# A change to a kernel

A Trainium2 kernel in raw Bass. Each change is traced through the code before it is run; then its result is given, and at the end why.

## The inputs

From the reference program:

~~~python
D_MODEL = 1024
BATCH = 1
SEQ = 1024
DEPTH = 1
CHUNK = 64
CONV_WIDTH = D_MODEL
CONV_GROUPS = 16
CONV_K = 3
LRU_WIDTH = D_MODEL
LRU_HEADS = 16
LRU_HEAD_DIM = LRU_WIDTH // LRU_HEADS
LRU_CONV_K = 4
LRU_C = 8.0
D_FF = ((-(-8 * D_MODEL // 3)) + 255) // 256 * 256
RMS_EPS = 1e-6
IN_WIDTHS = (CONV_WIDTH, CONV_WIDTH, CONV_WIDTH, LRU_WIDTH, LRU_WIDTH, D_MODEL, D_MODEL)
IN_TOTAL = sum(IN_WIDTHS)
SPLIT_POINTS = tuple(int(v) for v in np.cumsum(IN_WIDTHS)[:-1])
D_MIX = 2 * D_MODEL
SSD_WIDTH = D_MIX // 2
SSD_HEAD_DIM = 64
SSD_HEADS = SSD_WIDTH // SSD_HEAD_DIM
SSD_GROUPS = 2
SSD_STATE = 128
SSD_CONV = 4
SSD_XBC = SSD_WIDTH + 2 * SSD_GROUPS * SSD_STATE
ML_WIDTH = D_MIX - SSD_WIDTH
ML_HEADS = 8
ML_HEAD_DIM = ML_WIDTH // ML_HEADS
ML_CONV = 4
IN_COLS = (SSD_WIDTH + SSD_XBC + SSD_HEADS) + (4 * ML_WIDTH + 2 * ML_HEADS)
MOE_GROUPS = 4
EXPERTS_PER_GROUP = 8
N_EXPERTS = MOE_GROUPS * EXPERTS_PER_GROUP
TOP_K = 2
D_EXPERT = D_MODEL // 2
EPS = 1e-6
def setup_inputs(seed=0):
    out = dict(first_inputs(seed))
    for name, value in second_inputs(seed + 1).items():
        if name != "x":
            out[name + "_2"] = value
    return out
def setup_inputs(seed=0):
    import zlib
    import numpy as np
    out = dict(_drawn_inputs(seed))
    spreads = {}
    factors = {'lru_ba': 8.0,
     'lru_bx': 6.587,
     'gate_bias': 4.955,
     'ml_conv_b_2': 4.792,
     'ml_i_bias_2': 64.0,
     'ml_norm_w_2': 3.8,
     'router_g_b_2': 11.458,
     'router_e_b_2': 12.808,
     'norm_f_w_2': 8.193,
     'ssd_conv_b_2': 3.663,
     'ssd_norm_w_2': 4.361,
     'norm2_w_2': 3.383}
    for name, (base, spread) in spreads.items():
        noise = np.random.default_rng([zlib.crc32(name.encode()), seed]).standard_normal(out[name].shape)
        drawn = base * np.exp(spread * noise) if base else spread * noise
        out[name] = __import__('jax').numpy.asarray(drawn.astype(out[name].dtype))
    for name, factor in factors.items():
        out[name] = (out[name] * factor).astype(out[name].dtype)
    return out
~~~

## The kernel

This version passes the check below. Parts that the changes do not touch are left out, as marked.

~~~python
from contextlib import ExitStack
import concourse.bass as bass
from concourse import mybir
F32 = mybir.dt.float32
F32R = mybir.dt.float32r
I32 = mybir.dt.int32
U32 = mybir.dt.uint32
ACT = mybir.ActivationFunctionType
ALU = mybir.AluOpType
AX = mybir.AxisListType.X
P = 128
EPS = 1e-6
USED = []
def wait(eng, sem, value):
    if isinstance(value, int) and value <= 0:
        return
    eng.wait_ge(sem, value)
def steps(eng, n, body, end=None):
# ... lines 19 to 23 left out
    def __init__(self, eng, sem, per=0):
        self.eng, self.sem, self.per, self.base, self.n = eng, sem, per, 0, 0
# ... lines 26 to 30 left out
    def wait(self):
        self.eng.wait_ge(self.sem, self.base + self.n)
# ... lines 33 to 42 left out
    def sb(self, name, shape, dt=F32):
        return self.ctx.enter_context(self.nc.sbuf_tensor(name, shape, dt))
    def ps(self, name, shape, dt=F32):
        return self.ctx.enter_context(self.nc.psum_tensor(name, shape, dt))
    def sem(self, name):
        s = self.nc.alloc_semaphore(name)
        USED.append(s)
        return s
    def sems(self, name, n):
        return [self.sem(f"{name}{i}") for i in range(n)]
def recycle_semaphores(nc):
    nc.clear_and_free_semaphores(list(USED))
    nc.all_engine_barrier()
    USED.clear()
def f32(ap):
    return ap.bitcast(F32)
# ... lines 59 to 69 left out
def norm_parts(nc, c, tag, x_tm, gain_row, out_hl, x_dram=None, x_out=None, row_gain=None, rows_out=None, x_ready=None,
               turned=None):
# ... lines 72 to 89 left out
    s_x = c.sems(f"{tag}_x_loaded", tiles if x_dram is not None else 0)
# ... lines 91 to 99 left out
    s_hi = c.sem(f"{tag}_high")
    s_lo = c.sem(f"{tag}_low")
# ... lines 102 to 209 left out
def norm_transpose(nc, tag, x_tm, gain_row, out_hl, x_dram=None, x_out=None, row_gain=None):
# ... lines 211 to 256 left out
def mm3(nc, out, w_hl, x_hl, first, last):
    nc.tensor.matmul(out, w_hl[0], x_hl[0], start=first, stop=False)
    nc.tensor.matmul(out, w_hl[0], x_hl[1], start=False, stop=False)
    return nc.tensor.matmul(out, w_hl[1], x_hl[0], start=False, stop=last)
def first_mixers(nc, A, h_hl, scr):
    S, D = A.x.shape[1], A.x.shape[2]
    KT, FT, HALF = D // P, D // P, S // 2
# ... lines 264 to 270 left out
    with ExitStack() as ctx:
        c = Core(nc, ctx)
        stage = c.sb("m1_stage", [P, 3, KT, P])
        w_hl = [c.sb(f"m1_w_hl{s}", [P, 2, KT, P], F32R) for s in range(3)]
# ... lines 275 to 296 left out
        loaded = c.sems("m1_w_loaded", 3)
        s_hi, s_lo, s_mm = c.sem("m1_w_high"), c.sem("m1_w_low"), c.sem("m1_products")
# ... lines 299 to 309 left out
        w_v = A.w_in[0].rearrange("(k p) (j f m) -> p k j f m", p=P, m=P, f=FT)
# ... lines 311 to 517 left out
def merge_mixers(nc, A, scr, hl):
    S, D = A.x.shape[1], A.x.shape[2]
    KT, HALF = D // P, S // 2
    with ExitStack() as ctx:
# ... lines 522 to 527 left out
        stage = c.sb("mg_stage", [P, 2, KT, P])
        w_hl = [c.sb(f"mg_w_hl{s}", [P, 2, KT, P], F32R) for s in range(2)]
# ... lines 530 to 532 left out
        s_mm, s_read, s_sum, s_mh, s_ml = (c.sem("mg_products"), c.sem("mg_gated"), c.sem("mg_summed"),
                                                  c.sem("mg_high"), c.sem("mg_low"))
        block = ctx.enter_context(nc.Block(no_gpsimd_drain=True))
        w_v = [w[0].rearrange("(k p) (m n) -> p k m n", p=P, n=P) for w in (A.w_out_a, A.w_out_b)]
# ... lines 537 to 627 left out
def add_product(nc, tag, x_tm, hl, w_v, x_dram=None, norm=None):
    tiles, D = x_tm.shape[1], x_tm.shape[2]
    HALF, K = D // 2, hl.shape[2]
    NB, NS = 4, 4
    with ExitStack() as ctx:
        c = Core(nc, ctx)
        stage = c.sb(f"{tag}_stage", [P, NS, HALF])
        w_hl = [c.sb(f"{tag}_w_hl{h}", [P, 2, K, HALF], F32R) for h in range(2)]
        ps = [c.ps(f"{tag}_ps{b}", [P, HALF]) for b in range(NB)]
        s_w, s_x = c.sems(f"{tag}_w_loaded", NS), c.sem(f"{tag}_x_loaded")
        s_hi, s_lo, s_mm, s_add = c.sem(f"{tag}_w_high"), c.sem(f"{tag}_w_low"), c.sem(f"{tag}_products"), c.sem(f"{tag}_added")
# ... lines 639 to 711 left out
def feed_forward(nc, A, x_tm, hl):
    tiles, D = x_tm.shape[1], x_tm.shape[2]
    S = tiles * P
    KT, HALF = D // P, 512
# ... lines 716 to 718 left out
    NB = 4
    with ExitStack() as ctx:
# ... lines 721 to 730 left out
        s_hi, s_lo = c.sems("ff_w_high", 3), c.sems("ff_w_low", 3)
# ... lines 732 to 735 left out
        w_v = [w[0].rearrange("(k p) (f m) -> p k f m", p=P, m=P) for w in (A.w_ffn_gate, A.w_ffn_up)]
# ... lines 737 to 845 left out
def narrow_rows(nc, ps, w_hl, hl):
    KT, HALF = hl.shape[2], ps.shape[2]
# ... lines 848 to 855 left out
        last = nc.tensor.transpose(ps[:, t], rows[:, t * P:(t + 1) * P], ident[0:n, 0:n])
    return last
SSD_HEADS, SSD_GROUPS, ML_HEADS = 16, 2, 8
class Over:
    def __init__(self, nc, at, end):
        self.nc, self.at, self.end = nc, at, end
    def take(self, name, shape, dt=F32):
        n = 4
        for s in shape[1:]:
            n *= s
        t = self.nc.alloc_sbuf_tensor_at(name, shape, dt, offset=self.at)
        self.at += -(-n // 32) * 32
        assert self.at <= self.end, name
        return t
def projections(nc, A, x_tm, at, hl, scr):
    KT, S = hl.shape[2], hl.shape[3]
    T, D, HALF = S // P, KT * P, 512
    NB, NS, NH = 4, 4, 4
# ... lines 874 to 883 left out
    K = 4
# ... lines 885 to 890 left out
    with ExitStack() as ctx:
# ... lines 892 to 898 left out
        stage = c.sb("pj_stage", [P, NS, HALF])
        out = c.sb("pj_out", [P, NB, HALF])
        at_w = nc.sbuf_base
        w_hl = [c.sb(f"pj_w_hl{h}", [P, 2, KT, HALF], F32R) for h in range(2)]
        gone = Over(nc, at_w, nc.sbuf_base)
        s_w, s_ost = c.sems("pj_w_loaded", NS), c.sems("pj_out_stored", NB)
        s_hi, s_lo, s_mm, s_out = c.sem("pj_w_high"), c.sem("pj_w_low"), c.sem("pj_products"), c.sem("pj_out_ready")
# ... lines 906 to 914 left out
        c_w, c_st = c.sems("pc_w_loaded", 2), c.sems("pc_stored", 2)
# ... lines 916 to 918 left out
        upper, cum_rows = gone.take("gv_upper", [P, P]), gone.take("gv_cum_rows", [HS, S])
        neg_g, g_r = gone.take("gv_neg_g", [HM, S]), gone.take("gv_g", [HM, S])
        ps_cum = ps[0:HS, 1:3].rearrange("p a n -> p (a n)")
        s_up, s_pcum, s_cum, s_cumst = (c.sem(f"gv_{n}") for n in ("ones_set", "cum_summed", "cum_ready", "cum_stored"))
        gates = gone.take("gv_gates", [P, T, NG])
        bias, alog = gone.take("gv_bias", [P, NG]), gone.take("gv_alog", [P, HS])
        sgn = gone.take("gv_x", [P, T, HS + HM])
        t1, t2, t3, t4 = (gone.take(f"gv_t{n}", [P, T, HS + HM]) for n in range(4))
        ident = gone.take("gv_ident", [P, P])
        rows, ones = gone.take("gv_rows", [HM, 2, S]), gone.take("gv_ones", [HM, P])
        b_r, u_r = gone.take("gv_b", [HM, S]), gone.take("gv_u", [HM, S])
        m0 = gone.take("gv_m0", [HM, T + 1])
        e_in, e_out = gone.take("gv_e_in", [HM, 3, S]), gone.take("gv_e_out", [HM, 3, S])
# ... lines 932 to 935 left out
        s_gm, s_gr, s_gt = c.sem("pg_products"), c.sem("pg_rows_copied"), c.sem("pg_turned")
        s_in, s_id, s_ch, s_abs, s_e = (c.sem(f"gv_{n}") for n in ("loaded", "consts", "dve_chain", "abs_ready", "exp"))
# ... lines 938 to 943 stand in the diff
            for n in range(NH * KT):
                h, k = divmod(n, KT)
                wait(sp, s_lo, n - NS + 1)
                sp.dma_start(stage[:, n % NS], row_w[h][:, k]).then_inc(s_w[n % NS], 16)
# ... lines 948 to 960 left out
            sp.wait_ge(s_mm, NH * T)
            for row, off in ((A.ssd_dt_bias_2[0], 0), (A.ml_i_bias_2[0], HS), (A.ml_f_bias_2[0], HS + HM)):
                n = row.shape[0]
                sp.dma_start(bias[:, off:off + n], row.rearrange("(a n) -> a n", a=1).broadcast_to([P, n])).then_inc(s_in, 16)
            sp.dma_start(alog[:], A.ssd_a_log_2[0].rearrange("(a n) -> a n", a=1).broadcast_to([P, HS])).then_inc(s_in, 16)
# ... lines 966 to 971 stand in the diff
            on_pool(pool)
            stores(pool)
            for g in range(NH * T):
                h, t = divmod(g, T)
# ... lines 976 to 982 left out
            pool.wait_ge(s_mm, NH * T)
# ... lines 984 to 993 left out
            for f in range(NCOL):
                if f == 12:
                    pool.wait_ge(s_cum, 2)
                    pool.wait_ge(s_er, 1)
                    for n, src in ((0, neg_g[:]), (1, e_out[:, 0])):
                        pool.dma_start(scr.rows[:, n].rearrange("t h n -> h t n"),
                                       src.rearrange("h (t n) -> h t n", n=P)).then_inc(s_cumst, 16)
                    pool.dma_start(scr.cum.rearrange("t h n -> h t n"),
                                   cum_rows[:].rearrange("h (t n) -> h t n", n=P)).then_inc(s_cumst, 16)
# ... lines 1003 to 1007 left out
            for b in range(NB):
                pool.wait_ge(s_ost[b], 16 * (NH * T // NB))
            for b in range(2):
                pool.wait_ge(c_st[b], 16 * (NCOL // 2))
            pool.wait_ge(s_cumst, 48)
        @block.scalar
        def _(act):
            def w_high(n):
# ... lines 1016 to 1023 stand in the diff
                    act.wait_ge(s_ost[g % NB], 16 * (g // NB))
                nc.scalar.activation(out[:, g % NB], ps[:, g % NB], ACT.Copy if g < 2 * T else ACT.Silu).then_inc(s_out, 1)
            def c_high(f):
# ... lines 1027 to 1029 left out
                nc.scalar.activation(cw_hl[b][:, 0], cstage[:, b], ACT.Copy).then_inc(c_hi, 1)
            def free_result(f):
                b = f % 2
                if f < 2:
                    act.wait_ge(s_ost[2 * b], 16 * (NH * T // NB))
                    act.wait_ge(s_ost[2 * b + 1], 16 * (NH * T // NB))
                else:
                    act.wait_ge(c_st[b], 16 * (f // 2))
            def read(f):
# ... lines 1039 to 1041 left out
                if f < NCV:
                    wait(act, c_conv, f - 1)
                    nc.scalar.activation(xb[b][:, K - 1:], pair, ACT.Copy).then_inc(c_read, 1)
# ... lines 1045 to 1070 left out
            for n in range(3):
                w_high(KT + n)
            for g in range(2, NH * T):
                h, t = divmod(g, T)
                if h + 1 < NH and not (h == 0 and t < 3):
                    w_high(KT * (h + 1) + t)
                row_out(g)
                if g == 3 * T:
                    act.wait_ge(s_gin, 32)
                    nc.scalar.activation(g_hl[:, 0], gstage[:], ACT.Copy).then_inc(s_gh, 1)
# ... lines 1081 to 1083 left out
            for f in range(1, NCOL):
# ... lines 1085 to 1088 left out
                    silu(f - 2)
                if f == 2:
                    act.wait_ge(s_abs, 1)
# ... lines 1092 to 1097 stand in the diff
            read(NCOL - 1)
        @block.vector
        def _(dve):
            v, ch = nc.vector, Chain(dve, s_ch)
            conv = Chain(dve, c_dv, K - 1)
# ... lines 1103 to 1109 stand in the diff
                v.tensor_tensor(cw_hl[b][:, 1], cstage[:, b], f32(cw_hl[b][:, 0]), ALU.subtract).then_inc(c_lo, 1)
            def work(f):
                b = f % 2
# ... lines 1113 to 1122 left out
            wide = lambda ap: ap.unsqueeze(1).to_broadcast([P, T, ap.shape[1]])
# ... lines 1124 to 1126 left out
            def gate_sizes():
                dve.wait_ge(s_in, 64)
# ... lines 1129 to 1142 left out
            def gate_maxima(tiles):
                for k in tiles:
                    cut = slice(k * P, (k + 1) * P)
# ... lines 1146 to 1151 left out
                    ch.inc(v.scalar_tensor_tensor(e_in[:, 1, cut], b_r[:, cut], -1.0, g_r[:, cut], ALU.mult, ALU.subtract))
                    ch.link(v.tensor_scalar(e_in[:, 2, cut], u_r[:, cut], g_r[:, last], None, ALU.subtract))
            norm_x(dve, 0)
            for t in range(T):
# ... lines 1156 to 1161 left out
                if t < KT // 2:
                    w_low(2 * t)
                    w_low(2 * t + 1)
# ... lines 1165 to 1167 left out
            for n in range(KT, NH * KT):
                w_low(n)
            dve.wait_ge(s_gh, 1)
            v.tensor_tensor(g_hl[:, 1], gstage[:], f32(g_hl[:, 0]), ALU.subtract).then_inc(s_gl, 1)
# ... lines 1172 to 1174 left out
            dve.wait_ge(c_zero, 2)
            for f in range(1, NCOL):
# ... lines 1177 to 1182 stand in the diff
                    dve.wait_ge(s_id, 4)
                    gate_sizes()
# ... lines 1185 to 1205 left out
        def _(pe):
            def product(g):
# ... lines 1208 to 1212 left out
                for k in range(KT):
                    if t == 0:
                        pe.wait_ge(s_lo, h * KT + k + 1)
                    last = mm3(nc, ps[:, g % NB], (hl[:, 0, k, tok], hl[:, 1, k, tok]),
                               (w_hl[h % 2][:, 0, k], w_hl[h % 2][:, 1, k]), k == 0, k == KT - 1)
                last.then_inc(s_mm, 1)
# ... lines 1219 to 1236 left out
            for f in range(NCOL):
                column(f)
                if f == 0:
                    pe.wait_ge(s_gl, 1)
                    pe.wait_ge(s_out, NH * T)
# ... lines 1242 to 1246 left out
                elif f == 5:
                    pe.wait_ge(s_gate, 1)
                    for k in range(T):
                        cut = slice(k * P, (k + 1) * P)
                        nc.tensor.transpose(ps_r[:, 0, cut], gates[:, k, HS:HS + HM], ident[:])
                        last = nc.tensor.transpose(ps_r[:, 1, cut], t4[:, k, HS:], ident[:])
# ... lines 1253 to 1259 left out
                elif f == 10:
                    pe.wait_ge(s_er, 1)
                    for k in range(T):
                        cut = slice(k * P, (k + 1) * P)
                        for n in range(4):
# ... lines 1265 to 1303 stand in the diff
        (d_xdt, d_xdec, d_cb, d_m, d_y1, d_yb, d_y, d_st, d_ch, d_rs, d_n, d_yt, d_yl, d_add) = (
            c.sem(f"sd_dve_{n}") for n in ("xdt", "xdec", "cb", "m", "y1", "psB_read", "y", "state", "chain", "rstd", "normed",
                                           "yt", "low", "added"))
        (g_x, g_l, g_st) = (c.sem(f"sd_pool_{n}") for n in ("x", "causal", "state"))
# ... lines 1308 to 1315 stand in the diff
            return 5 * k + (6 if k + 1 < NC else 3) + j
        @block.sync
        def _(sp):
            def chunk_loads(k):
                if k >= 2:
# ... lines 1321 to 1327 stand in the diff
                    sp.wait_ge(d_y, k - 1)
                sp.dma_start(z[:, k % 2], scr.z[k]).then_inc(s_z[k % 2], 16)
# ... lines 1330 to 1341 stand in the diff
        def _(pool):
            nc.gpsimd.memset(upper[:], 1.0).then_inc(s_c0, 1)
            nc.gpsimd.memset(ident[:], 0.0).then_inc(s_c0, 1)
            nc.gpsimd.memset(after[:], 1.0).then_inc(s_c0, 1)
            nc.gpsimd.memset(neg[:], 0.0).then_inc(s_c0, 1)
            nc.gpsimd.memset(ones[:], 1.0).then_inc(s_c1, 1)
            nc.gpsimd.memset(eps[:], EPS).then_inc(s_c1, 1)
            pool.wait_ge(s_c0, 4)
            nc.gpsimd.affine_select(out=upper[:], in_=upper[:], compare_op=ALU.is_ge, fill=0.0, base=0, pattern=[[1, P]],
                                    channel_multiplier=-1).then_inc(s_c1, 1)
            nc.gpsimd.affine_select(out=neg[:], in_=neg[:], compare_op=ALU.is_ge, fill=-1e30, base=0, pattern=[[1, P]],
                                    channel_multiplier=-1).then_inc(s_c1, 1)
            nc.gpsimd.affine_select(out=after[:], in_=after[:], compare_op=ALU.is_gt, fill=0.0, base=0, pattern=[[-1, P]],
# ... lines 1355 to 1374 stand in the diff
                    pool.wait_ge(p_inter, k)
                    pool.wait_ge(d_st, k)
# ... lines 1377 to 1382 left out
        def _(act):
            def front(k):
# ... lines 1385 to 1387 left out
                for j in range(2):
                    n = front_use(k, j)
                    act.wait_ge(p_A, n + 1)
                    nc.scalar.activation(x_r[:, j * 512:(j + 1) * 512], psA[:, n % 2], ACT.Copy).then_inc(a_A, 1)
                n = front_use(k, 2)
                act.wait_ge(p_A, n + 1)
# ... lines 1394 to 1407 stand in the diff
            nc.scalar.activation(e3[:], sums, ACT.Exp).then_inc(a_e, 1)
            front(0)
# ... lines 1410 to 1417 stand in the diff
                    decay(k + 1, 0)
                act.wait_ge(d_y, k + 1)
                for g in range(G):
                    cut = slice(g * GW, (g + 1) * GW)
                    nc.scalar.activation(sq[:, cut], y[:, cut], ACT.Square, accum_out=ssq[:, g:g + 1]).then_inc(a_sq, 1)
                act.wait_ge(a_sq, G * (k + 1))
                wait(act, d_rs, k)
# ... lines 1425 to 1433 stand in the diff
        @block.vector
        def _(dve):
            v, ch = nc.vector, Chain(dve, d_ch)
            both = lambda ps: ps[:].rearrange("p a (h d) -> p (a h) d", d=HD)
            def inputs(k):
                dve.wait_ge(a_A, 3 * k + 2)
                wait(dve, p_in, k)
                v.tensor_tensor(heads(xdt[:]), heads(x_r[:]), per_head(scr.dt[:, k]), ALU.mult).then_inc(d_xdt, 1)
                dve.wait_ge(d_xdt, k + 1)
                wait(dve, p_state, k)
                v.tensor_tensor(heads(xdec[:]), heads(xdt[:]), per_head(e3[:, 1, k]), ALU.mult).then_inc(d_xdec, 1)
# ... lines 1445 to 1447 left out
                dve.wait_ge(d_cb, k + 1)
            def matrices(k, g):
# ... lines 1450 to 1460 stand in the diff
                for h in range(2):
# ... lines 1462 to 1476 stand in the diff
                    dve.wait_ge(p_A, result_use(k - 1, 1) + 1)
                    v.tensor_tensor(heads(y[:]), both(psC), per_head(e3[:, 0, k]), ALU.mult).then_inc(d_y1, 1)
# ... lines 1479 to 1486 left out
                ch.link(v.tensor_tensor(y[:], y[:], xd[:], ALU.add))
# ... lines 1488 to 1502 left out
                for g in range(G):
                    cut = slice(g * GW, (g + 1) * GW)
# ... lines 1505 to 1515 stand in the diff
                    dve.wait_ge(p_A, n + 1)
                    v.tensor_tensor(yt[:, 4 * j:4 * j + 4], quad(n), norm[:, 4 * j:4 * j + 4].unsqueeze(2).to_broadcast([P, 4, P]),
                                    ALU.mult).then_inc(d_yt, 1)
                dve.wait_ge(a_yh, k + 1)
                v.tensor_tensor(yh[:, 1], yt[:], f32(yh[:, 0]), ALU.subtract).then_inc(d_yl, 1)
            add(NC - 1)
        @block.tensor
        def _(pe):
# ... lines 1524 to 1530 left out
            def take(n):
                if n >= 2:
                    pe.wait_ge(*readers[n - 2])
            def front(k):
                b = k % 2
                pe.wait_ge(s_xbc[b], 16 * (k // 2 + 1))
                for j in range(2):
                    n = front_use(k, j)
                    take(n)
                    for t in range(4):
                        last = nc.tensor.transpose(quad(n)[:, t], xbc[:, b, 4 * j + t], ident[:])
                    last.then_inc(p_A, 1)
                n = front_use(k, 2)
                take(n)
                for g in range(G):
                    last = nc.tensor.transpose(psA[:, n % 2, g * P:(g + 1) * P], xbc[:, b, XT + g], ident[:])
                last.then_inc(p_A, 1)
            def c_times_b(k):
                b = k % 2
                wait(pe, d_yb, k)
                for g in range(G):
                    last = mm(cbt[:, g], xbc[:, b, XT + g], xbc[:, b, XT + G + g], start=True, stop=True)
                last.then_inc(p_cb, 1)
# ... lines 1554 to 1565 stand in the diff
                pe.wait_ge(d_n, G * (k + 1))
                for j in range(2):
                    n = result_use(k, j)
                    take(n)
# ... lines 1570 to 1572 left out
            pe.wait_ge(s_c1, 6)
# ... lines 1574 to 1578 left out
            for k in range(NC):
                b = k % 2
                if k:
                    pe.wait_ge(d_st, k)
                    for g in range(G):
                        last = mm(psC[:, g], xbc[:, b, XT + G + g], state[:, g * GW:(g + 1) * GW], start=True, stop=True)
                    last.then_inc(p_inter, 1)
                pe.wait_ge(d_xdt, k + 1)
                for h in range(H):
                    if h % HG == 0:
                        pe.wait_ge(d_m, G * k + h // HG + 1)
# ... lines 1590 to 1605 left out
def mlstm_chunks(nc, A, x_tm, hl, scr):
    NC, H, D = scr.T, ML_HEADS, P
    SCALE = float(D) ** -0.5
    W, KT = H * D, hl.shape[2]
    V1 = D + 1
    TRIPLES = [(0, 3), (3, 6), (6, 8)]
    NJ, QH, HALF, NS = len(TRIPLES), 4, 512, 4
    NE, NGR = A.router_e_w_2.shape[2], A.router_g_w_2.shape[2]
    NL = NE + NGR
    with ExitStack() as ctx:
        c = Core(nc, ctx)
        neg, ident, last_row, eps = c.sb("ml_neg", [P, P]), c.sb("ml_ident", [P, P]), c.sb("ml_last_row", [P, P]), c.sb("ml_eps", [P, 1])
# ... lines 1618 to 1623 left out
        yh = c.sb("ml_y_hl", [P, 2, H, P], F32R)
# ... lines 1625 to 1630 left out
        xn, hrow, stage = later[:, 0], later[:, 1], later[:].rearrange("p a (b n) -> p (a b) n", n=HALF)
# ... lines 1632 to 1642 left out
        (s_c0, s_c1, s_ones, s_par, s_gr) = (c.sem(f"ml_{n}") for n in ("const_steps", "consts", "ones", "params", "gain_rows_loaded"))
        s_qk, s_v, s_rows = (c.sems(f"ml_{n}_loaded", 2) for n in ("qk", "v", "rows_g"))
        s_o, s_inter = c.sem("ml_o_loaded"), c.sem("ml_rows_inter_loaded")
        s_w, s_whi, s_wlo, s_wlp = c.sems("w1_w_loaded", NS), c.sem("w1_w_high"), c.sem("w1_w_low"), c.sem("w1_w_low_by_pool")
# ... lines 1647 to 1656 left out
        w_v = A.w_out_2[0].rearrange("(k p) n -> p k n", p=P)[:, KT:]
        NW = 2 * KT
# ... lines 1659 to 1758 left out
        def _(act):
# ... lines 1760 to 1764 left out
            def w_high(n):
                h, k = divmod(n, KT)
                act.wait_ge(s_w[n % NS], 16 * (n // NS + 1))
                nc.scalar.activation(hl[:, 0, k, h * HALF:(h + 1) * HALF], stage[:, n % NS], ACT.Copy).then_inc(s_whi, 1)
# ... lines 1769 to 1818 left out
        def _(dve):
# ... lines 1820 to 1859 left out
            def score(k, g):
                hs = slice(g * QH, (g + 1) * QH)
# ... lines 1862 to 1865 left out
            def key(k, g):
                hs = slice(g * QH, (g + 1) * QH)
# ... lines 1868 to 1877 left out
            def w_low(n):
                h, k = divmod(n, KT)
                cut = slice(h * HALF, (h + 1) * HALF)
                dve.wait_ge(s_whi, n + 1)
                v.tensor_tensor(hl[:, 1, k, cut], stage[:, n % NS], f32(hl[:, 0, k, cut]), ALU.subtract).then_inc(s_wlo, 1)
            def add(k, h):
                dve.wait_ge(p_w1, 2 * k + h + 1)
                dst = x_tm[:, k, h * HALF:(h + 1) * HALF]
                v.tensor_tensor(dst, dst, ps_w[:], ALU.add).then_inc(d_add, 1)
# ... lines 1887 to 1900 left out
            def gated(k):
                dve.wait_ge(s_o, 16 * (k + 1))
                wait(dve, a_yh, k)
                for j in range(2):
                    n = uses[f"y{j}", k]
                    hs = slice(j * QH, (j + 1) * QH)
# ... lines 1907 to 1955 left out
        def _(pe):
# ... lines 1957 to 1965 left out
            def take(n):
                if n >= 2:
                    pe.wait_ge(*readers[n - 2])
                return n
# ... lines 1970 to 2009 left out
            def out_product(k, h):
                cut = slice(h * HALF, (h + 1) * HALF)
# ... lines 2012 to 2061 left out
def route(nc, A, hl, scr, c, block, mem):
    T, KT = scr.T, hl.shape[2]
# ... lines 2064 to 2067 left out
    before, ones, ident = c.sb("rt_before", [P, P]), c.sb("rt_ones", [P, P]), mem.ident
# ... lines 2069 to 2087 left out
    s_c, s_c0, s_cf = c.sem("rt_consts"), c.sem("rt_const_steps"), c.sem("rt_const_copies")
# ... lines 2089 to 2216 left out
class Room:
    def __init__(self, ap):
        self.ap, self.at = ap, 0
    def take(self, shape):
        n = 1
        for s in shape:
            n *= s
        ap = self.ap[:, self.at:self.at + n]
        self.at += n
        assert self.at <= self.ap.shape[1]
        if len(shape) == 1:
            return ap
        if len(shape) == 2:
            return ap.rearrange("p (a b) -> p a b", b=shape[1])
        return ap.rearrange("p (a b c) -> p a b c", b=shape[1], c=shape[2])
def expert_memory(c, A, hl):
    NE, D, F = A.exp_w_gate_2.shape[1:]
    KT, FT, NU, NS = D // P, F // P, 12, 6
    mem = Names()
    mem.stage = c.sb("ex_stage", [P, NS, D])
    old = hl[:].rearrange("p a k s -> p (a k s)")
    mem.w_hl = [c.sb(f"ex_w_hl{u}", [P, 2, D], F32R)[:] for u in range(4)]
    mem.w_hl += [old[:, 2 * D * u:2 * D * (u + 1)].rearrange("p (a n) -> p a n", a=2) for u in range(NU - 4)]
    mem.xg = c.sb("ex_rows", [P, 2, D])
    at = c.nc.sbuf_base
# ... lines 2242 to 2251 left out
def experts(nc, A, scr, c, block, mem):
    NE, D, F = A.exp_w_gate_2.shape[1:]
    KT, FT, NU, NS = D // P, F // P, 12, 6
    PAIRS = 2 * scr.T * P
    assert NE % 2 == 0 and F == 512 and D == 1024
    stage, w_hl, xg, xs_hl = mem.stage, mem.w_hl, mem.xg, mem.xs_hl
    silu, act_f, a_hl, ys, ident = mem.silu, mem.act_f, mem.a_hl, mem.ys, mem.ident
    ps_g, ps_u, ps_a, ps_d, ps_x = mem.ps_g, mem.ps_u, mem.ps_a, mem.ps_d, mem.ps_x
    s_w, s_row, s_st = c.sems("ex_w_loaded", NS), c.sems("ex_rows_gathered", 2), c.sems("ex_ys_stored", 2)
    s_hi, s_lo, s_use = c.sem("ex_w_high"), c.sem("ex_w_low"), c.sem("ex_w_used")
# ... lines 2262 to 2264 left out
    def number(e, u):
        at = e + 1 if u >= 8 else e
        if isinstance(at, int) and at in (0, NE):
# ... lines 2268 to 2275 left out
    def loads(e, u):
        if isinstance(e, int):
            return 16 * (number(e, u) // NS + 1)
        at = e + 1 if u >= 8 else e
# ... lines 2280 to 2305 left out
    def main():
# ... lines 2307 to 2328 left out
        def _(act):
# ... lines 2330 to 2336 left out
            def step(i, last=False):
                for b in range(2):
# ... lines 2339 to 2342 left out
                    end, first = last and b == 1, isinstance(e, int) and e == 0
# ... lines 2344 to 2382 left out
        def _(dve):
# ... lines 2384 to 2387 left out
            def step(i, last=False):
                for b in range(2):
# ... lines 2390 to 2394 left out
                    end, first = last and b == 1, isinstance(e, int) and e == 0
# ... lines 2396 to 2470 left out
def further_tiles(nc, A, scr):
    NE, D, F = A.exp_w_gate_2.shape[1:]
    KT, FT, NX = D // P, F // P, scr.NX
    PAIRS = 2 * scr.T * P
    with ExitStack() as ctx:
        c = Core(nc, ctx)
        stage = c.sb("fx_stage", [P, 4, D])
        w_hl = c.sb("fx_w_hl", [P, 2, 4, D], F32R)
# ... lines 2479 to 2486 left out
        s_w, s_hi, s_lo, s_use = c.sem("fx_w_loaded"), c.sem("fx_w_high"), c.sem("fx_w_low"), c.sem("fx_w_used")
# ... lines 2488 to 2539 left out
        def _(dve):
            v = nc.vector
            dve.sem_inc(s_lo, 1)
            def body(j):
# ... lines 2544 to 2555 left out
                v.tensor_tensor(a_hl[:, 1], ps_a[:], f32(a_hl[:, 0]), ALU.subtract).then_inc(s_al, 1)
            for_tiles(dve, body)
        @block.tensor
        def _(pe):
            pe.sem_inc(s_use, 1)
            pe.wait_ge(s_id, 1)
            def body(j):
# ... lines 2563 to 2567 left out
                for r, ps in enumerate((ps_g, ps_u)):
                    pe.wait_ge(s_lo, 3 * j + r + 2)
# ... lines 2570 to 2578 left out
                pe.wait_ge(s_lo, 3 * j + 4)
# ... lines 2580 to 2586 left out
def combine(nc, A, scr, x_tm, out):
    T, D, NB = scr.T, A.x.shape[2], 4
    with ExitStack() as ctx:
# ... lines 2590 to 2594 left out
        s_y = c.sems("cb_gathered", NB)
        s_g, s_eps, s_a, s_x, s_sq, s_std, s_rs, s_res = (c.sem(f"cb_{n}") for n in (
            "gain_loaded", "eps_ready", "first_added", "added", "squared", "std_ready", "rstd_ready", "result"))
        s_st = c.sems("cb_stored", 2)
        block = ctx.enter_context(nc.Block(no_gpsimd_drain=True))
        @block.sync
        def _(sp):
            sp.dma_start(rowg[:], A.norm_f_w_2.rearrange("(a n) -> a n", a=1).broadcast_to([P, D])).then_inc(s_g, 16)
            def rows(t):
                wait(sp, s_x, t - NB + 1)
# ... lines 2605 to 2618 left out
        def _(act):
            act.wait_ge(s_eps, 1)
            for t in range(T):
                act.wait_ge(s_x, t + 1)
# ... lines 2623 to 2626 left out
        def _(dve):
            v = nc.vector
            def add(t):
                dve.wait_ge(s_y[t % NB], 16 * (t // NB + 1))
                v.scalar_tensor_tensor(x_tm[:, t], y[:, t % NB, 0], scr.gate[:, 0, t:t + 1], x_tm[:, t], ALU.mult, ALU.add).then_inc(s_a, 1)
                dve.wait_ge(s_a, t + 1)
                v.scalar_tensor_tensor(x_tm[:, t], y[:, t % NB, 1], scr.gate[:, 1, t:t + 1], x_tm[:, t], ALU.mult, ALU.add).then_inc(s_x, 1)
# ... lines 2634 to 2645 left out
def routed_experts(nc, A, scr, hl):
    with ExitStack() as ctx:
        c = Core(nc, ctx)
        mem = expert_memory(c, A, hl)
        block = ctx.enter_context(nc.Block(no_gpsimd_drain=True))
        chosen = route(nc, A, hl, scr, c, block, mem)
        ahead, main = experts(nc, A, scr, c, block, mem)
# ... lines 2653 to 2659 stand in the diff
    scr = Names()
    scr.T, scr.NX = T, 2 * T - 1
    scr.NT = NE + 2 * T
    dram = lambda name, shape, dt=F32: nc.dram_tensor(f"scratch_{name}", shape, dt).ap()
    scr.ya, scr.yb, scr.sga, scr.sgb = (dram(n, [KT, P, S]) for n in ("y_a", "y_b", "gate_a", "gate_b"))
    scr.o, scr.cum = dram("o", [T, P, ML_HEADS, P]), dram("cum", [T, SSD_HEADS, P])
    scr.rows = dram("ml_rows", [T, 2, ML_HEADS, P])
    NGR = A.router_g_w_2.shape[2]
    scr.gl = ctx.enter_context(nc.sbuf_tensor("group_logits", [P, T, NGR], F32))
    scr.el = ctx.enter_context(nc.sbuf_tensor("expert_logits", [P, T, NE], F32))
    scr.z, scr.v = dram("silu_z", [T, P, D]), dram("v", [T, P, D])
    scr.xbc, scr.qk = dram("xbc", [T, P, 12, P]), dram("qk", [T, P, 2 * ML_HEADS, P])
    scr.x4, scr.h = dram("x4", [S, D]), dram("h", [S, D])
    scr.ys = dram("ys", [2 * S, D])
    scr.gate = ctx.enter_context(nc.sbuf_tensor("pair_gates", [P, 2, T], F32))
    scr.row = ctx.enter_context(nc.sbuf_tensor("pair_rows", [P, scr.NT], U32))
    scr.lst = ctx.enter_context(nc.sbuf_tensor("expert_rows", [P, scr.NT], U32))
    scr.more = ctx.enter_context(nc.sbuf_tensor("further_tiles", [P, scr.NX + 1], I32))
    return scr
def program(nc, A, out):
# ... lines 2680 to 2691 stand in the diff
            scr.cols = right("ml_cols", [P, T, 4, ML_HEADS])
            at = nc.sbuf_base
            with nc.sbuf_tensor("x_rows2", [P, T, KT * P], F32) as x_tm:
                add_product(nc, "wo", x_tm, hl, A.w_o[0].rearrange("(k p) n -> p k n", p=P), x_dram=A.x[0],
# ... lines 2696 to 2708 stand in the diff
_INS = ["x", "ln1_g", "w_in", "conv_a_w", "conv_b_w", "conv_b_b", "lru_wa", "lru_ba", "lru_wx", "lru_bx",
        "lru_lambda", "w_out_a", "w_out_b", "gate_bias", "w_o", "ln2_g", "w_ffn_gate", "w_ffn_up",
        "w_ffn_down", "final_g", "norm1_w_2", "w_in_2", "ssd_conv_w_2", "ssd_conv_b_2", "ssd_dt_bias_2",
        "ssd_a_log_2", "ssd_d_2", "ssd_norm_w_2", "ml_conv_w_2", "ml_conv_b_2", "ml_i_bias_2", "ml_f_bias_2",
        "ml_norm_w_2", "w_out_2", "norm2_w_2", "router_g_w_2", "router_g_b_2", "router_e_w_2", "router_e_b_2",
# ... lines 2714 to 2731 left out
~~~

## The check

Each version is built for the chip and then run in the instruction-level simulator with its race detector on. The run must end, and the outputs must be finite and agree with the reference within bounds. A version can fail by a data race, a semaphore race, a deadlock, NaN or inf, wrong values, a read of memory that it has not written, or a refusal by the build. The simulator fills memory that was never written with NaN and refuses most reads of bytes that still belong to an earlier tile.

## Change 1, to the kernel above

~~~diff
--- before.py
+++ after.py
@@ -938,6 +938,12 @@
         s_gate, s_t, s_er, s_t2 = c.sem("gv_gates_ready"), c.sem("gv_rows_turned"), c.sem("gv_rows_exp"), c.sem("gv_cols_turned")
         s_rows, s_gv = c.sem("gv_rows_ready"), c.sem("gv_cols_ready")
         block = ctx.enter_context(nc.Block(no_gpsimd_drain=True))
+        w2_v = A.w_out_2[0].rearrange("(k p) n -> p k n", p=P)
+        W2_FROM, N_ROW = 13, NH * KT
+        kept = Over(nc, at_w, gone.end)
+        w2_hl = [kept.take(f"w2_hl{h}", [P, 2, KT, HALF], F32R) for h in range(2)]
+        w_dst = lambda h: w_hl[h % 2] if h < NH else w2_hl[h - NH]
+        w2_of = {W2_FROM + m: N_ROW + m for m in range(2 * KT)}
         @block.sync
         def _(sp):
             loads(sp)
@@ -966,6 +972,11 @@
             for f in range(2, NCOL):
                 sp.wait_ge(c_lo, f - 1)
                 sp.dma_start(cstage[:, f % 2], col_w(f)).then_inc(c_w[f % 2], 16)
+                if f in w2_of:
+                    n = w2_of[f]
+                    h, k = divmod(n - N_ROW, KT)
+                    sp.wait_ge(s_lo, n - NS + 1)
+                    sp.dma_start(stage[:, n % NS], w2_v[:, k, h * HALF:(h + 1) * HALF]).then_inc(s_w[n % NS], 16)
         NPAR = 16 * (2 * (K + 1) + 1)
         @block.gpsimd
         def _(pool):
@@ -1016,8 +1027,10 @@
                 h, k = divmod(n, KT)
                 act.wait_ge(s_w[n % NS], 16 * (n // NS + 1))
                 if h >= 2:
-                    act.wait_ge(s_mm, (h - 1) * T)
-                nc.scalar.activation(w_hl[h % 2][:, 0, k], stage[:, n % NS], ACT.Copy).then_inc(s_hi, 1)
+                    act.wait_ge(s_mm, min(h - 1, NH) * T)
+                if n == N_ROW:
+                    act.wait_ge(s_cumst, 48)
+                nc.scalar.activation(w_dst(h)[:, 0, k], stage[:, n % NS], ACT.Copy).then_inc(s_hi, 1)
             def row_out(g):
                 act.wait_ge(s_mm, g + 1)
                 if g >= NB:
@@ -1092,6 +1105,8 @@
                     nc.scalar.activation(t1[:], t1[:], ACT.Exp, scale=-1.0).then_inc(s_e, 1)
                     act.wait_ge(s_in, 64)
                     nc.scalar.activation(alog[:], alog[:], ACT.Exp).then_inc(s_e, 1)
+                if f in w2_of:
+                    w_high(w2_of[f])
                 if f == 9:
                     act.wait_ge(s_rows, 1)
                     nc.scalar.activation(e_out[:], e_in[:], ACT.Exp).then_inc(s_er, 1)
@@ -1103,7 +1118,7 @@
             def w_low(n):
                 h, k = divmod(n, KT)
                 dve.wait_ge(s_hi, n + 1)
-                v.tensor_tensor(w_hl[h % 2][:, 1, k], stage[:, n % NS], f32(w_hl[h % 2][:, 0, k]), ALU.subtract).then_inc(s_lo, 1)
+                v.tensor_tensor(w_dst(h)[:, 1, k], stage[:, n % NS], f32(w_dst(h)[:, 0, k]), ALU.subtract).then_inc(s_lo, 1)
             def c_low(f):
                 b = f % 2
                 dve.wait_ge(c_hi, f + 1)
@@ -1177,6 +1192,8 @@
                 if f >= 2:
                     c_low(f)
                 work(f - 1)
+                if f in w2_of:
+                    w_low(w2_of[f])
                 if f == 1:
                     gate_rows()
                 elif f == 2:
@@ -1265,39 +1282,39 @@
                             src = rows[:, 0, cut] if n == 0 else e_out[:, n - 1, cut]
                             last = nc.tensor.transpose(ps_c[:, k, n], src, ident[0:HM, 0:HM])
                     last.then_inc(s_t2, 1)
+    return w2_hl
 def identity(nc, pool, s_done, s_step, ident, steps_before=2):
     nc.gpsimd.memset(ident, 0.0).then_inc(s_step, 1)
     pool.wait_ge(s_step, steps_before + 1)
     nc.gpsimd.affine_select(out=ident, in_=ident, compare_op=ALU.not_equal, fill=1.0, base=0, pattern=[[-1, P]],
                             channel_multiplier=1).then_inc(s_done, 1)
-def ssd_chunks(nc, A, x_tm, hl, scr):
+def ssd_chunks(nc, A, x_tm, at_hl, w2, scr):
     NC, H, G, W = scr.T, SSD_HEADS, SSD_GROUPS, 1024
     HG, HD, XT = H // G, W // H, W // P
-    GW, HALF, NS = W // G, 512, 4
+    GW, HALF = W // G, 512
     with ExitStack() as ctx:
         c = Core(nc, ctx)
+        old = Over(nc, at_hl, at_hl + 16 * W * 4)
         upper, ident, ones, after = (c.sb(f"sd_{n}", [P, P]) for n in ("upper", "ident", "ones", "after"))
         neg = c.sb("sd_neg", [P, P])
         d_row, norm, eps = c.sb("sd_d", [P, H]), c.sb("sd_norm", [P, XT]), c.sb("sd_eps", [P, 1])
         e3 = c.sb("sd_e3", [P, 3, NC, H])
         ncum = c.sb("sd_neg_cum", [P, NC, H])
-        xbc, z = c.sb("sd_xbc", [P, 2, XT + 2 * G, P]), c.sb("sd_z", [P, 2, W])
-        cum_l = c.sb("sd_cum_l", [P, H, P])
-        x_r, xdt, xdec, xd = (c.sb(f"sd_{n}", [P, W]) for n in ("x", "xdt", "xdec", "xd"))
+        xbc, z = old.take("sd_xbc", [P, 2, XT + 2 * G, P]), old.take("sd_z", [P, 2, W])
+        cum_l = old.take("sd_cum_l", [P, H, P])
+        x_r, xdt, xdec, xd = (old.take(f"sd_{n}", [P, W]) for n in ("x", "xdt", "xdec", "xd"))
         b_r, cbm = c.sb("sd_b", [P, G, P]), c.sb("sd_cb", [P, G, P])
-        lt = c.sb("sd_l", [P, 2, H, P])
+        lt = old.take("sd_l", [P, 2, H, P])
         state = c.sb("sd_state", [P, W])
         y, sq = c.sb("sd_y", [P, W]), c.sb("sd_sq", [P, W])
         ssq, std, rstd = c.sb("sd_ssq", [P, G]), c.sb("sd_std", [P, G]), c.sb("sd_rstd", [P, G])
         yt, yh = c.sb("sd_yt", [P, XT, P]), c.sb("sd_y_hl", [P, 2, XT, P], F32R)
-        stage = c.sb("w2_stage", [P, NS, HALF])
         psA, psB, psC, psD = (c.ps(f"sd_ps{n}", [P, 2, 512]) for n in "ABCD")
         sums = psD[:, 0, 0:3 * NC * H].rearrange("p (n k h) -> p n k h", n=3, h=H)
         cbt = psB[:, 0, 0:G * P].rearrange("p (g n) -> p g n", g=G)
         quad = lambda n: psA[:, n % 2].rearrange("p (h n) -> p h n", n=P)
-        (s_in, s_c0, s_c1, s_c2, s_x) = (c.sem(f"sd_{n}") for n in ("loaded", "const_steps", "consts", "ones_ready", "x_loaded"))
+        (s_in, s_nm, s_c0, s_c1, s_x) = (c.sem(f"sd_{n}") for n in ("d_loaded", "norm_loaded", "const_steps", "consts", "x_loaded"))
         s_xbc, s_z, s_cum = c.sems("sd_xbc_loaded", 2), c.sems("sd_z_loaded", 2), c.sem("sd_cum_loaded")
-        s_w, s_whi, s_wlo = c.sems("w2_w_loaded", NS), c.sem("w2_w_high"), c.sem("w2_w_low")
         (p_sums, p_A, p_cb, p_in, p_inter, p_state, p_w2) = (
             c.sem(f"sd_pe_{n}") for n in ("sums", "psA_written", "cb", "intra", "inter", "state", "out"))
         (a_e, a_A, a_l, a_sq, a_std, a_yh) = (c.sem(f"sd_act_{n}") for n in ("exps", "psA_read", "decay", "squares", "std", "high"))
@@ -1308,8 +1325,6 @@
         block = ctx.enter_context(nc.Block(no_gpsimd_drain=True))
         heads = lambda ap: ap.rearrange("p (h d) -> p h d", d=HD)
         per_head = lambda ap: ap.unsqueeze(2).to_broadcast([P, H, HD])
-        w_v = A.w_out_2[0].rearrange("(k p) n -> p k n", p=P)
-        NW = 2 * XT
         def front_use(k, j):
             return j if k == 0 else 5 * k - 2 + j
         def result_use(k, j):
@@ -1321,7 +1336,7 @@
                     sp.wait_ge(p_state, k - 1)
                 sp.dma_start(xbc[:, k % 2], scr.xbc[k]).then_inc(s_xbc[k % 2], 16)
                 if k >= 1:
-                    sp.wait_ge(g_l, k)
+                    sp.wait_ge(g_l, G * k)
                 sp.dma_start(cum_l[:].rearrange("p h n -> p (h n)"),
                              scr.cum[k].rearrange("(a h) n -> a (h n)", a=1).broadcast_to([P, H * P])).then_inc(s_cum, 16)
                 if k >= 2:
@@ -1330,12 +1345,8 @@
             chunk_loads(0)
             sp.dma_start(d_row[:], A.ssd_d_2[0].rearrange("(a n) -> a n", a=1).broadcast_to([P, H])).then_inc(s_in, 16)
             with nc.allow_non_contiguous_dma(reason="gain column layout"):
-                sp.dma_start(norm[:], A.ssd_norm_w_2[0].rearrange("(k p) -> p k", p=P)).then_inc(s_in, 16)
+                sp.dma_start(norm[:], A.ssd_norm_w_2[0].rearrange("(k p) -> p k", p=P)).then_inc(s_nm, 16)
             chunk_loads(1)
-            for n in range(NW):
-                h, k = divmod(n, XT)
-                wait(sp, s_wlo, n - NS + 1)
-                sp.dma_start(stage[:, n % NS], w_v[:, k, h * HALF:(h + 1) * HALF]).then_inc(s_w[n % NS], 16)
             for k in range(2, NC):
                 chunk_loads(k)
         @block.gpsimd
@@ -1355,20 +1366,23 @@
                                     channel_multiplier=1).then_inc(s_c1, 1)
             nc.gpsimd.affine_select(out=ident[:], in_=ident[:], compare_op=ALU.not_equal, fill=1.0, base=0,
                                     pattern=[[-1, P]], channel_multiplier=1).then_inc(s_c1, 1)
-            pool.dma_start(x_tm[:], scr.x4.rearrange("(t p) d -> p t d", p=P)).then_inc(s_x, 16)
             def causal(k):
                 pool.wait_ge(s_cum, 16 * (k + 1))
                 wait(pool, p_in, k - 1)
-                nc.gpsimd.tensor_tensor(lt[:, k % 2], cum_l[:], neg[:].unsqueeze(1).to_broadcast([P, H, P]),
-                                        ALU.add).then_inc(g_l, 1)
+                for g in range(G):
+                    hs = slice(g * HG, (g + 1) * HG)
+                    nc.gpsimd.tensor_tensor(lt[:, k % 2, hs], cum_l[:, hs], neg[:].unsqueeze(1).to_broadcast([P, HG, P]),
+                                            ALU.add).then_inc(g_l, 1)
             def skip(k):
                 pool.wait_ge(a_A, 3 * k + 2)
                 wait(pool, d_y, k)
                 nc.gpsimd.tensor_tensor(heads(xd[:]), heads(x_r[:]), per_head(d_row[:]), ALU.mult).then_inc(g_x, 1)
             pool.wait_ge(s_c1, 6)
             causal(0)
-            pool.wait_ge(s_in, 32)
+            pool.wait_ge(s_in, 16)
             skip(0)
+            pool.dma_start(x_tm[:], scr.x4.rearrange("(t p) d -> p t d", p=P)).then_inc(s_x, 16)
+            pool.wait_ge(d_m, G)
             causal(1)
             for k in range(NC):
                 if k:
@@ -1394,14 +1408,10 @@
                 wait(act, p_state, k)
                 nc.scalar.activation(b_r[:].rearrange("p g n -> p (g n)"), psA[:, n % 2, 0:G * P], ACT.Copy).then_inc(a_A, 1)
             def decay(k, g):
-                act.wait_ge(g_l, k + 1)
+                act.wait_ge(g_l, G * k + g + 1)
                 for h in range(g * HG, (g + 1) * HG):
                     last = nc.scalar.activation(lt[:, k % 2, h], lt[:, k % 2, h], ACT.Exp, bias=ncum[:, k, h:h + 1])
                 last.then_inc(a_l, 1)
-            def w_high(n):
-                h, k = divmod(n, XT)
-                act.wait_ge(s_w[n % NS], 16 * (n // NS + 1))
-                nc.scalar.activation(hl[:, 0, k, h * HALF:(h + 1) * HALF], stage[:, n % NS], ACT.Copy).then_inc(s_whi, 1)
             act.wait_ge(s_c1, 6)
             act.wait_ge(p_sums, 1)
             nc.scalar.activation(ncum[:], sums[:, 0], ACT.Copy, scale=-1.0).then_inc(a_e, 1)
@@ -1410,8 +1420,6 @@
             act.wait_ge(a_e, 2)
             decay(0, 0)
             decay(0, 1)
-            for n in range(XT):
-                w_high(n)
             for k in range(NC):
                 if k + 1 < NC:
                     front(k + 1)
@@ -1425,9 +1433,6 @@
                 nc.scalar.activation(std[:], ssq[:], ACT.Sqrt, scale=1.0 / GW, bias=eps[:]).then_inc(a_std, 1)
                 if k + 1 < NC:
                     decay(k + 1, 1)
-                if k == 0:
-                    for n in range(XT, NW):
-                        w_high(n)
                 act.wait_ge(d_yt, 2 * k + 2)
                 wait(act, p_w2, 2 * k)
                 nc.scalar.activation(yh[:, 0], yt[:], ACT.Copy).then_inc(a_yh, 1)
@@ -1450,11 +1455,6 @@
                 dve.wait_ge(a_l, G * k + g + 1)
                 m = lt[:, k % 2, g * HG:(g + 1) * HG]
                 v.tensor_tensor(m, m, cbm[:, g].unsqueeze(1).to_broadcast([P, HG, P]), ALU.mult).then_inc(d_m, 1)
-            def w_low(n):
-                h, k = divmod(n, XT)
-                cut = slice(h * HALF, (h + 1) * HALF)
-                dve.wait_ge(s_whi, n + 1)
-                v.tensor_tensor(hl[:, 1, k, cut], stage[:, n % NS], f32(hl[:, 0, k, cut]), ALU.subtract).then_inc(s_wlo, 1)
             def add(k):
                 if k == 0:
                     dve.wait_ge(s_x, 16)
@@ -1462,15 +1462,12 @@
                     dve.wait_ge(p_w2, 2 * k + h + 1)
                     dst = x_tm[:, k, h * HALF:(h + 1) * HALF]
                     v.tensor_tensor(dst, dst, psD[:, h], ALU.add).then_inc(d_add, 1)
-            dve.wait_ge(s_in, 32)
             dve.wait_ge(s_c1, 6)
             dve.wait_ge(a_e, 2)
             inputs(0)
             c_by_b(0)
             matrices(0, 0)
             matrices(0, 1)
-            for n in range(XT):
-                w_low(n)
             for k in range(NC):
                 if k:
                     dve.wait_ge(p_inter, k)
@@ -1505,11 +1502,10 @@
                     v.tensor_scalar(y[:, cut], y[:, cut], rstd[:, g:g + 1], None, ALU.mult).then_inc(d_n, 1)
                 if k + 1 < NC:
                     matrices(k + 1, 1)
-                if k == 0:
-                    for n in range(XT, NW):
-                        w_low(n)
+                if k:
+                    add(k - 1)
                 else:
-                    add(k - 1)
+                    dve.wait_ge(s_nm, 16)
                 wait(dve, a_yh, k)
                 for j in range(2):
                     n = result_use(k, j)
@@ -1554,12 +1550,9 @@
             def out_product(k):
                 pe.wait_ge(d_yl, k + 1)
                 for h in range(2):
-                    cut = slice(h * HALF, (h + 1) * HALF)
-                    if k == 0:
-                        pe.wait_ge(s_wlo, XT * (h + 1))
                     wait(pe, d_add, 2 * (k - 1) + h + 1)
                     for t in range(XT):
-                        last = mm3(nc, psD[:, h], (yh[:, 0, t], yh[:, 1, t]), (hl[:, 0, t, cut], hl[:, 1, t, cut]),
+                        last = mm3(nc, psD[:, h], (yh[:, 0, t], yh[:, 1, t]), (w2[h][:, 0, t], w2[h][:, 1, t]),
                                    t == 0, t == XT - 1)
                     last.then_inc(p_w2, 1)
             def result(k):
@@ -2653,7 +2646,6 @@
         ahead()
         chosen()
         main()
-    recycle_semaphores(nc)
 def scratch(nc, ctx, A):
     S, D, NE = A.x.shape[1], A.x.shape[2], A.router_e_w_2.shape[2]
     T, KT = S // P, D // P
@@ -2680,12 +2672,12 @@
     T, KT = A.x.shape[1] // P, A.x.shape[2] // P
     with ExitStack() as ctx:
         scr = scratch(nc, ctx, A)
+        at_hl = nc.sbuf_base
         hl = ctx.enter_context(nc.sbuf_tensor("h_hl", [P, 2, KT, A.x.shape[1]], F32R))
         with nc.sbuf_tensor("x_rows", [P, T, KT * P], F32) as x_tm:
             norm_transpose(nc, "n1", x_tm, A.ln1_g[0], hl, x_dram=A.x[0])
         first_mixers(nc, A, hl, scr)
         merge_mixers(nc, A, scr, hl)
-        recycle_semaphores(nc)
         with ExitStack() as mixers:
             right = lambda name, shape: mixers.enter_context(nc.sbuf_tensor(name, shape, F32, side="right"))
             scr.dt, scr.adt = right("dt", [P, T, SSD_HEADS]), right("adt", [P, T, SSD_HEADS])
@@ -2696,13 +2688,11 @@
                             norm=("n2", A.ln2_g[0], {}))
                 feed_forward(nc, A, x_tm, hl)
                 recycle_semaphores(nc)
-                projections(nc, A, x_tm, at, hl, scr)
-            recycle_semaphores(nc)
+                w2_hl = projections(nc, A, x_tm, at, hl, scr)
             x_tm = ctx.enter_context(nc.sbuf_tensor("x_rows3", [P, T, KT * P], F32))
-            ssd_chunks(nc, A, x_tm, hl, scr)
+            ssd_chunks(nc, A, x_tm, at_hl, w2_hl, scr)
             recycle_semaphores(nc)
             mlstm_chunks(nc, A, x_tm, hl, scr)
-        recycle_semaphores(nc)
         routed_experts(nc, A, scr, hl)
         further_tiles(nc, A, scr)
         combine(nc, A, scr, x_tm, out[0])
~~~

### Trace

1. Hunks in order.
- projections: `w2_v`, `W2_FROM, N_ROW = 13, NH * KT`, `kept`, `w2_hl` placed from `at_w`, `w_dst`, `w2_of`.
- projections sync: sixteen further loads into `stage`, on `s_w`.
- projections scalar: `w_high` takes a new destination, `min(h - 1, NH)` and a wait on `s_cumst`; calls are added in the column loop.
- projections vector: `w_low` takes the new destination; calls are added. The function returns `w2_hl`.
- ssd_chunks: large buffers move to `old` over `hl`; `stage`, `s_w`, `s_whi`, `s_wlo` go; `s_in` splits into `s_in` and `s_nm`; `g_l` counts G per chunk; the `x_tm` load moves; `d_m` gates `causal(1)`; `out_product` reads `w2`.
- Four calls of `recycle_semaphores` go; `at_hl` is recorded and passed.

2. Bytes of `w2_hl`. One piece [P, 2, 8, 512] in 4-byte elements is 32768 bytes per partition, so two are 65536. `w_hl` allocates exactly two such buffers between `at_w` and `nc.sbuf_base`, and `gone.end` is that base. The assert in `take` holds at equality.

3. Which indices exist? KT = 8, T = 8, NH = 4, so N_ROW = 32 and `w2_of` maps f = 13..28 to n = 32..47. The scratch shapes give 12 xbc, 16 qk and 8 o columns, which suggests NCOL = 36; the assignment itself is left out. f = 28 then lies inside the loops of SP, ACT and DVE. n = 32 gives h = 4, `w2_hl[0]`; n = 47 gives h = 5, k = 7. The SP line uses `divmod(n - N_ROW, KT)`, giving half 0 or 1 and rows 0 to 7 of `w2_v`, the same slices as the removed `w_v[:, k, h*HALF:...]`.

4. Stage slots. n = 32 uses slot 0 after `s_lo` >= 29, so w_low(28), the slot's last reader, has finished; the ACT read preceded it through `s_hi`. n = 36 needs 33, given at f = 13 while the load is issued at f = 17. n = 47 needs 44, given by n = 43 at f = 24. ACT waits 16 * (n // 4 + 1): 144 for n = 32, the ninth use of slot 0. Each slot has one DMA in flight, so counts cannot mix.

5. Does the old content of the region still have readers at n = 32? The row products finished: PE waits `s_out` NH * T before the gate product, and ACT itself made those outputs from `s_mm`. `min(h - 1, NH)` gives 24 and then 32, both reachable. Without the min, h = 5 would ask for 32 also, so it is harmless.
The Pool DMAs of `neg_g`, `e_out` and `cum_rows` raise `s_cumst` to 48, and ACT waits for that. PE transposes of `rows`, `gates`, `t4`, `e_out` stand at f = 5 and f = 10, behind which come columns 11 and 12; ACT's read(12) waits for column 12's product, and matmuls complete in program order. DVE gate work up to iteration 11 precedes work(11), whose completion silu(11) needs. Any gate work of DVE after that would be in left-out lines; a read of a `gone` buffer there would be open.

6. Can the wait on `s_cumst` close a cycle? Pool reaches f == 12 after dealing with columns 0..11. ACT at f = 13 issues `silu(f - 2)`, that is column 11, before the added `w_high` line. `s_er` was given at ACT f = 9 and `s_cum` is gate work. So Pool reaches its DMAs without anything behind ACT's wait. A start one column earlier would have waited for its own silu; 13 is just late enough.

7. DVE and ACT in iteration f = 20, n = 39. ACT: read(19), silu(18), w_high(39). DVE: c_low(20), work(19), w_low(39), waiting `s_hi` 40. ACT's silu(18) needs work(18), from DVE iteration 19. SP at f = 20 needs `c_lo` 19 and `s_lo` 36, both given at f = 18 and before. No cycle.
Conversion order is monotone, 0..31 then 32..47, so `s_hi` and `s_lo` keep their meaning.

8. Are conv buffers such as `cw_hl`, `xb`, `cstage` in `gone`? Their lines are left out. The `gone` objects shown are filled only after `sp.wait_ge(s_mm, NH * T)`, whereas column weights are prepared to run straight behind the rows, so they belong elsewhere by that evidence.

9. `old` in ssd_chunks: xbc 12288, z 8192, cum_l 8192, four [P, W] 16384, lt 16384; total 61440 against 65536. `hl` is 2*8*1024*4 = 65536 from `at_hl`. Its last readers are the column products of the previous block. mlstm_chunks overwrites `hl` with its own weights later, behind the ssd block and a recycle.

10. Do ssd's ordinary buffers reach `w2_hl`? After `x_rows3`, placed where `x_rows2` was: constants 2560, d/norm/eps 128, e3 1536, ncum 512, b_r and cbm 2048, state, y, sq 12288, small 96, yt 4096, yh 8192: 31456 bytes. In projections `at_w` lies past the same 32 KiB plus `stage` 8192, `out` 8192 and the buffers of lines 892 to 898. Those must supply at least 15072 bytes; a norm's gain row and row buffers are of that size, but the lines are left out. This stays the riskiest placement.

11. `g_l`. causal(0) gives 1, 2; chunk_loads(1) waits G * 1 = 2 before rewriting `cum_l`; chunk_loads(7) waits 14. decay(0, 1) waits 2, decay(7, 0) waits 15, decay(7, 1) waits 16. All equal the half they read. Pool halves of `lt` are [P, 8, P], and `neg` is broadcast to HG.

12. `pool.wait_ge(d_m, G)`: matrices(0, 0) and (0, 1) need decay(0, ·), xdt and cb of chunk 0, none of them behind causal(1). `skip(0)` precedes it, so `g_x` is not held. SP chunk_loads(1) needs only `g_l` 2. It closes.

13. Split parameters. Pool is the printed reader of `d_row`, with `s_in` 16 ahead. `norm` is read by DVE in yt; at k = 0 the else arm waits `s_nm` 16 first. The `x_tm` load still has `s_x` before add(0). psD bank 0 held `sums`; PE's first output product waits `d_yl`, long after ACT's exps of `sums`, so the removed `s_wlo` wait protected only weights, now finished before the block.

14. Removed recycles. The end of a Block and the kernel's own waits already separate first_mixers from merge_mixers with no recycle, so ordering there does not rest on one. Names are distinct. Counts: the ssd list is about 40 and projections roughly 60; the last segment (mlstm, route, experts, further tiles, combine) roughly 125, with left-out parts. The Trainium skill's overview gives 256 semaphores on the core, of which some are reserved; the rough sums stay below.

15. Operands: `w2[h][:, 0, t]` is a [P, 512] F32R slice, one PSUM bank of output, written by ACT and DVE as before; K order 0..7 matches yh.

16. Weighing: no printed line gives a race, a cycle or a wrong index. The riskiest new access is ACT's write of `w2_hl[0]` over gate buffers, closed by `act.wait_ge(s_cumst, 48)` and silu(11). Placement against `at_w` and the semaphore total remain partly unseen. The forecast is that it passes.

Verdict before the run: it passes the check (chance of passing: 74 in 100).

### Result

The version passed the check. It also gave the right result on a Trainium2 chip.

## Why change 1 passed

A near version read memory that it had not written, or went out of bounds:

~~~text
RuntimeError: Attempt to read data for sbuf tensor w2_hl0_10552 (id: 128) accessed memory that's potentially conflicting with
  - pj_w_hl0 (line 44, 
~~~

From that version to this one:

~~~diff
--- before.py
+++ after.py
@@ -941,4 +941,7 @@
         w2_v = A.w_out_2[0].rearrange("(k p) n -> p k n", p=P)
         W2_FROM, N_ROW = 13, NH * KT
+        kept = Over(nc, at_w, gone.end)
+        w2_hl = [kept.take(f"w2_hl{h}", [P, 2, KT, HALF], F32R) for h in range(2)]
+        w_dst = lambda h: w_hl[h % 2] if h < NH else w2_hl[h - NH]
         w2_of = {W2_FROM + m: N_ROW + m for m in range(2 * KT)}
         @block.sync
@@ -1028,5 +1031,5 @@
                 if n == N_ROW:
                     act.wait_ge(s_cumst, 48)
-                nc.scalar.activation(w_hl[h % 2][:, 0, k], stage[:, n % NS], ACT.Copy).then_inc(s_hi, 1)
+                nc.scalar.activation(w_dst(h)[:, 0, k], stage[:, n % NS], ACT.Copy).then_inc(s_hi, 1)
             def row_out(g):
                 act.wait_ge(s_mm, g + 1)
@@ -1116,5 +1119,5 @@
                 h, k = divmod(n, KT)
                 dve.wait_ge(s_hi, n + 1)
-                v.tensor_tensor(w_hl[h % 2][:, 1, k], stage[:, n % NS], f32(w_hl[h % 2][:, 0, k]), ALU.subtract).then_inc(s_lo, 1)
+                v.tensor_tensor(w_dst(h)[:, 1, k], stage[:, n % NS], f32(w_dst(h)[:, 0, k]), ALU.subtract).then_inc(s_lo, 1)
             def c_low(f):
                 b = f % 2
@@ -1280,5 +1283,5 @@
                             last = nc.tensor.transpose(ps_c[:, k, n], src, ident[0:HM, 0:HM])
                     last.then_inc(s_t2, 1)
-    return at_w
+    return w2_hl
 def identity(nc, pool, s_done, s_step, ident, steps_before=2):
     nc.gpsimd.memset(ident, 0.0).then_inc(s_step, 1)
@@ -1286,5 +1289,5 @@
     nc.gpsimd.affine_select(out=ident, in_=ident, compare_op=ALU.not_equal, fill=1.0, base=0, pattern=[[-1, P]],
                             channel_multiplier=1).then_inc(s_done, 1)
-def ssd_chunks(nc, A, x_tm, at_hl, at_w2, scr):
+def ssd_chunks(nc, A, x_tm, at_hl, w2, scr):
     NC, H, G, W = scr.T, SSD_HEADS, SSD_GROUPS, 1024
     HG, HD, XT = H // G, W // H, W // P
@@ -1293,6 +1296,4 @@
         c = Core(nc, ctx)
         old = Over(nc, at_hl, at_hl + 16 * W * 4)
-        kept = Over(nc, at_w2, at_w2 + 16 * W * 4)
-        w2 = [kept.take(f"w2_hl{h}", [P, 2, XT, HALF], F32R) for h in range(2)]
         upper, ident, ones, after = (c.sb(f"sd_{n}", [P, P]) for n in ("upper", "ident", "ones", "after"))
         neg = c.sb("sd_neg", [P, P])
@@ -1309,5 +1310,4 @@
         ssq, std, rstd = c.sb("sd_ssq", [P, G]), c.sb("sd_std", [P, G]), c.sb("sd_rstd", [P, G])
         yt, yh = c.sb("sd_yt", [P, XT, P]), c.sb("sd_y_hl", [P, 2, XT, P], F32R)
-        assert nc.sbuf_base <= at_w2
         psA, psB, psC, psD = (c.ps(f"sd_ps{n}", [P, 2, 512]) for n in "ABCD")
         sums = psD[:, 0, 0:3 * NC * H].rearrange("p (n k h) -> p n k h", n=3, h=H)
@@ -2689,7 +2689,7 @@
                 feed_forward(nc, A, x_tm, hl)
                 recycle_semaphores(nc)
-                at_w2 = projections(nc, A, x_tm, at, hl, scr)
+                w2_hl = projections(nc, A, x_tm, at, hl, scr)
             x_tm = ctx.enter_context(nc.sbuf_tensor("x_rows3", [P, T, KT * P], F32))
-            ssd_chunks(nc, A, x_tm, at_hl, at_w2, scr)
+            ssd_chunks(nc, A, x_tm, at_hl, w2_hl, scr)
             recycle_semaphores(nc)
             mlstm_chunks(nc, A, x_tm, hl, scr)
~~~

The easiest place to break is the handover of the converted `w_out_2` weights from `projections` to `ssd_chunks`. The bytes stay put, but the simulator also tracks which tensor wrote them. Here `kept.take(f"w2_hl{h}", ...)` makes the tensors in `projections`. `w_dst(h)` sends ACT's high part and the Vector low part for h = 4 and 5 to them, and `return w2_hl` hands the same objects to `out_product`. Writer and reader use one name.

The near version wrote `w_hl[h % 2]`, that is `pj_w_hl0` and `pj_w_hl1`, returned `at_w`, and made `w2_hl` afresh in `ssd_chunks` at that address. Its message is a read of `w2_hl0_10552` conflicting with `pj_w_hl0`. The first matmul of `out_product` on `w2[0]` is likely the read, since the message names no instruction. The deciding rule comes from the message and the stated check, not from a skill page. Because the address was equal, the near version's values would probably have been right on a chip (not run).

Reusing the old bytes is kept in order by `act.wait_ge(s_cumst, 48)`, for the Pool stores of `neg_g`, `e_out` and `cum_rows`, and by the column chain for the other gate buffers, partly in left-out lines.

The trace in hindsight. Steps 2 to 6 decided it: bytes, stage slots, and the old readers of the region. Recounted: 65536 bytes for two pieces, `s_lo` 29 and `s_w` 144 at n = 32, 61440 bytes in `old`, 31456 in the ordinary buffers, 40 semaphores in ssd. The near version's fault, name ownership, was never asked as a question; step 15 says only "written by ACT and DVE as before". Step 3 guessed NCOL = 36, steps 5 to 8 leaned on left-out lines, and step 14 estimated semaphores. The pass settles the semaphore total. Step 10's placement doubt is settled too: the near version got past `assert nc.sbuf_base <= at_w2` and reached a read.

To carry over. When data is handed from one block to the next by address, check that the tensor object the reader uses is the one the writers wrote, besides checking bytes and waits; in this simulator most reads through a new name, at an equal address, of bytes last written under the old name are refused; `gone` and `old` also place new names on old bytes, but write them before they read them.
